# A change to a kernel

A Trainium2 kernel in raw Bass. Each change is traced through the code before it is run; then its result is given, and at the end why.

## The inputs

From the reference program:

~~~python
D_MODEL = 2048
BATCH = 1
SEQ = 256
DEPTH = 1
MIX_WIDTH = D_MODEL
ATT_HEADS = 8
ATT_HEAD_DIM = (MIX_WIDTH // 2) // ATT_HEADS
ATT_WIDTH = ATT_HEADS * ATT_HEAD_DIM
DILATED_CONFIGS = ((128, 1), (512, 4), (2048, 16))
RET_HEADS = 8
RET_V_DIM = (MIX_WIDTH - ATT_WIDTH) // RET_HEADS
RET_K_DIM = RET_V_DIM // 2
RET_QK_WIDTH = RET_HEADS * RET_K_DIM
RET_WIDTH = RET_HEADS * RET_V_DIM
RET_CHUNK = 128
IN_WIDTHS = (ATT_WIDTH, ATT_WIDTH, ATT_WIDTH, RET_QK_WIDTH, RET_QK_WIDTH, RET_WIDTH, RET_WIDTH)
IN_WIDTH = sum(IN_WIDTHS)
IN_SPLITS = tuple(int(i) for i in np.cumsum(IN_WIDTHS)[:-1])
D_FF = ((8 * D_MODEL // 3 + 255) // 256) * 256
N_ADA = 9
EPS = 1e-6
kernel_name = 'hybrid_dilated_attn_retention_macaron_adaln'
_drawn_inputs = setup_inputs
def setup_inputs(seed: int = 0) -> dict:
    key = jax.random.key(seed)
    ks = jax.random.split(key, 16)
    D = D_MODEL
    f32 = jnp.float32
    def nrm(k, shape, scale):
        return jax.random.normal(k, shape, f32) * scale
    def gain(k):
        return 1.0 + 0.01 * jax.random.normal(k, (DEPTH, D), f32)
    return {
        'x': jax.random.normal(ks[0], (BATCH, SEQ, D), f32),
        'c': jax.random.normal(ks[1], (BATCH, D), f32),
        'w_ada': nrm(ks[2], (DEPTH, D, N_ADA * D), 0.5 * D ** -0.5),
        'b_ada': nrm(ks[3], (DEPTH, N_ADA * D), 0.01),
        'g_ffn1': gain(ks[4]),
        'w1_gate': nrm(ks[5], (DEPTH, D, D_FF), D ** -0.5),
        'w1_up': nrm(ks[6], (DEPTH, D, D_FF), D ** -0.5),
        'w1_down': nrm(ks[7], (DEPTH, D_FF, D), D_FF ** -0.5),
        'g_mix': gain(ks[8]),
        'w_in': nrm(ks[9], (DEPTH, D, IN_WIDTH), D ** -0.5),
        'w_out': nrm(ks[10], (DEPTH, MIX_WIDTH, D), MIX_WIDTH ** -0.5),
        'g_ffn2': gain(ks[11]),
        'w2_gate': nrm(ks[12], (DEPTH, D, D_FF), D ** -0.5),
        'w2_up': nrm(ks[13], (DEPTH, D, D_FF), D ** -0.5),
        'w2_down': nrm(ks[14], (DEPTH, D_FF, D), D_FF ** -0.5),
        'g_final': 1.0 + 0.01 * jax.random.normal(ks[15], (D,), f32),
    }
def setup_inputs(seed=0):
    import zlib
    import numpy as np
    out = dict(_drawn_inputs(seed))
    spreads = {}
    factors = {'b_ada': 5.944, 'g_ffn1': 8.0, 'g_mix': 8.0, 'g_ffn2': 8.0, 'g_final': 5.49}
    for name, (base, spread) in spreads.items():
        noise = np.random.default_rng([zlib.crc32(name.encode()), seed]).standard_normal(out[name].shape)
        drawn = base * np.exp(spread * noise) if base else spread * noise
        out[name] = __import__('jax').numpy.asarray(drawn.astype(out[name].dtype))
    for name, factor in factors.items():
        out[name] = (out[name] * factor).astype(out[name].dtype)
    return out
~~~

## The kernel

This version passes the check below. Parts that the changes do not touch are left out, as marked.

~~~python
from contextlib import ExitStack
import numpy as np
import concourse.bass as bass
import concourse.mybir as mybir
F32 = mybir.dt.float32
F32R = mybir.dt.float32r
BF16 = mybir.dt.bfloat16
ALU = mybir.AluOpType
ACT = mybir.ActivationFunctionType
AX = mybir.AxisListType
P = 128
T = 256
D = 2048
DT = D // P
FF = 5632
GW = 512
NT = GW // P
KC = 2
CH = KC * GW
RING = 4
HEADS = 8
# ... lines 22 to 25 left out
RET_SCALE = DK ** -0.5
NEG = -1.0e30
BODIES = FF // GW
FA = 6
EARLY = 4
# ... lines 31 to 36 stand in the diff
    def __init__(self, kind, n, side, chunks, ahead=None, tile0=0, column=0, parted=0, early_side=None):
        self.kind, self.n, self.side, self.chunks, self.count = kind, n, side, list(chunks), len(chunks)
        self.first, self.last = self.chunks[0], self.chunks[-1]
        self.ahead, self.tile0, self.column = ahead, tile0, column
        self.parted, self.early_side = parted, early_side
GATE, UP, DOWN, IN, OUT = "gate", "up", "down", "in", "out"
def early_steps():
    sets = [(8, 9, 10, 11), (4, 5, 6, 7), (0, 1, 2, 3)]
    order = [(0, 0, 0), (0, 1, 0), (1, 0, 0), (0, 1, 1), (1, 1, 0), (1, 0, 1), (1, 1, 1), (1, 0, 2), (1, 1, 2),
             (2, 0, 0), (2, 0, 1), (2, 0, 2), (1, 1, 3), (2, 0, 3), (1, 1, 4), (2, 1, 0), (2, 1, 1), (2, 1, 2), (2, 1, 3)]
# ... lines 47 to 52 stand in the diff
    def add(kind, side, count, first, tile0=0, column=0, early=(), early_side=None):
        g = Group(kind, numbers[kind], side, [*early, *range(first, first + count)], held.get(side), tile0, column,
                  len(early), early_side)
        numbers[kind] += 1
        held[side] = g
        groups.append(g)
    at = len(STEPS)
    for i in range(3 * SET):
        early = [c for c, (g, _) in enumerate(STEPS) if g == i]
        if i < SET:
            add((GATE, UP)[i % 2], i, 0, 0, early=early)
            groups[-1].parted = 0
        else:
            add((GATE, UP)[i % 2], i % 2, SLICES - len(early), at, early=early, early_side=i % SET)
            at += SLICES - len(early)
    marks = {}
    for f in range(2):
        for first, bodies in ((FA if f == 0 else 0, FA), (FA, BODIES)):
            for b in range(first, bodies):
                add(GATE, 0, SLICES, at)
                add(UP, 1, SLICES, at + SLICES)
                at += 2 * SLICES
            tiles = (bodies - (0 if bodies == FA else FA)) * NT
            for q in range(4):
                add(DOWN, q % 2, tiles // KC, at, column=q)
                at += tiles // KC
        if f == 0:
            marks["in"] = at
            for i in range(MIX_IN // GW):
                add(IN, i % 2, SLICES, at, tile0=i * NT)
                at += SLICES
            marks["out"] = at
            for q in range(4):
                add(OUT, q % 2, SLICES, at, column=q)
# ... lines 87 to 90 left out
GROUPS, MARKS = plan()
WHOLE, PARTED, LATER = GROUPS[:SET], GROUPS[SET:3 * SET], GROUPS[SET:]
ASIDE = sorted(PARTED, key=lambda g: g.chunks[g.parted - 1])
OPEN_END = len(STEPS)
OPEN_W = OPEN_END - 4
CHUNKS = MARKS["end"]
# ... lines 97 to 102 stand in the diff
FREED = {q: max(i for i, (t, k, _) in enumerate(UNITS) if QUARTERS.index((t, k // 4)) == q - 4) + 1 for q in range(4, 8)}
HEADS_FROM = MARKS["in"] + 35
ROT_AT = (MARKS["in"] + 57, MARKS["in"] + 65)
RET_FROM = MARKS["in"] + 71
ADA_ORDER = ([16 * v + k for s in range(SLICES) for v in (1, 0) for k in (2 * s, 2 * s + 1)]
# ... lines 108 to 111 left out
for g in GROUPS:
    if g.kind == UP:
# ... lines 114 to 123 left out
ADA_LOW = sum(at <= LOW_UNTIL for at in ADA_AT)
def vector_done(v):
    return ADA_AT[max(i for i, m in enumerate(ADA_ORDER) if m // DT == v) - ADA_EARLY]
def schedule():
# ... lines 128 to 130 left out
    def boundary(n, res):
        c0 = NORM_AT[n] - TAIL + 1
        put(c0 - 10, ("warm_root", n))
        sums = [(("tail_residual", 2 * res + t), ("tail_squares", 2 * n + t), ("root", 2 * n + t), ("inverse", 2 * n + t))
# ... lines 135 to 148 left out
    for i, c in enumerate(ADA_AT):
        put(c, ("ada", ADA_EARLY + i))
    for layer, v in enumerate(GATES):
# ... lines 152 to 155 left out
    for g in GROUPS:
        e = g.last
        if g.kind == GATE:
            put(e, ("silu", g.n))
        elif g.kind == UP:
# ... lines 161 to 168 left out
        else:
            n = next((n for n, c in NORM_AT.items() if c - 4 * g.count < e <= c), None)
# ... lines 171 to 181 left out
    for i, g in enumerate(PARTED):
        put(g.ahead.last + (0 if g.kind == GATE else 2), ("restore", i))
# ... lines 184 to 191 left out
    for i, c in enumerate(ROT_AT):
# ... lines 193 to 216 left out
def ring():
    extra = {NORM_AT[n] + 1 + i: RING + i for n in (1, 2) for i in range(2)}
    slot, before, user, turn = [], [], {}, 0
    for c in range(CHUNKS):
        if c in extra:
            at = extra[c]
        else:
            at, turn = turn % RING, turn + 1
        slot.append(at)
        before.append(user.get(at))
        user[at] = c
# ... lines 228 to 234 stand in the diff
    for c in range(first, OPEN_W):
        order.append(("w", c))
        if pending is not None:
            order.append(("low", pending))
            pending = None
        while i < ADA_EARLY and (c - first) * (ADA_EARLY - 8) >= (i - 7) * (last - first):
            order.append(("ada", i))
            i += 1
            if i % 4 == 0:
                pending = i // 4 - 1
# ... lines 245 to 250 stand in the diff
EARLY_COLS = sum(n for _, n in TABLE[:2])
def tables():
    i = np.arange(P)
    part = {"ident": np.eye(P), "eps": np.full((P, 2), EPS)}
# ... lines 255 to 260 left out
    count = sum(((dist >= 0) & (dist <= window) & (dist % dilation == 0)).astype(float)
# ... lines 262 to 268 left out
def build(nc, x_in, c_in, w_ada, b_ada, gains_in, g_final, w_all, table_in_hbm, out_t):
    with ExitStack() as ctx:
        def sb(name, shape, dt=F32):
            return ctx.enter_context(nc.sbuf_tensor(name, shape, dt))
        def sem(name):
            return ctx.enter_context(nc.semaphore(name))
        gate_hbm = nc.dram_tensor("gate_rows", (3, D), F32).ap()
        HID_BYTES = FA * NT * 2 * T * 4
        assert HID_BYTES == (MIX_IN // P) * T * 4 == EARLY * D * 4 + DT * T * 4
        low = (nc.sbuf_base + 31) // 32 * 32
        sb("stationary", [P, HID_BYTES // 4])
        xsp = sb("x_split", [P, DT, 2 * T], F32R)
        whi = sb("w_hi", [P, RING, CH], F32R)
        wlo = sb("w_lo", [P, RING, CH], F32R)
        xs = sb("residual", [P, 2, D])
        raw = sb("w_raw", [P, RING, CH])
# ... lines 285 to 289 left out
        ada = sb("ada", [P, 9 * DT])
# ... lines 291 to 293 left out
        c_row = sb("cond_row", [P, D])
        gate_row = sb("gate_row", [P, D])
# ... lines 296 to 300 left out
        root = sb("root", [P, 2])
        rinv = sb("inverse_root", [P, 2])
# ... lines 303 to 310 left out
        late_at = (nc.sbuf_usable_end - LATE * D * 4) // 512 * 512
        assert nc.sbuf_base <= late_at, (nc.sbuf_base, late_at)
        araw = nc.alloc_sbuf_tensor_at("ada_raw", [P, LATE, D], F32, offset=late_at)
        whx = nc.alloc_sbuf_tensor_at("w_hi_ahead", [P, 2, CH], F32R, offset=late_at)
        wlx = nc.alloc_sbuf_tensor_at("w_lo_ahead", [P, 2, CH], F32R, offset=late_at + 2 * CH * 4)
        hid = nc.alloc_sbuf_tensor_at("hidden", [P, FA, 2, NT * T], F32R, offset=low)
        hid_plain = nc.alloc_sbuf_tensor_at("hidden_plain", [P, FA, 2, NT * T], F32, offset=low)
        proj = nc.alloc_sbuf_tensor_at("projections", [P, MIX_IN // P, T], F32, offset=low)
        proj_r = nc.alloc_sbuf_tensor_at("projections_split", [P, MIX_IN // P, T], F32R, offset=low)
        ada_early = nc.alloc_sbuf_tensor_at("ada_early", [P, EARLY, D], F32, offset=low)
        xnt = nc.alloc_sbuf_tensor_at("x_turned", [P, DT, T], F32, offset=low + EARLY * D * 4)
        ada_low = nc.alloc_sbuf_tensor_at("ada_raw_low", [P, LATE, D], F32, offset=low + EARLY * D * 4)
        ps = ctx.enter_context(nc.psum_tensor("banks", [P, 8, 512], F32))
        tb, at = {}, 0
        for name, n in TABLE:
            tb[name] = tab[:, at:at + n]
            at += n
        ident, eps, cos, sin = tb["ident"], tb["eps"], tb["cos"], tb["sin"]
        mask, count = tb["mask"], tb["count"]
# ... lines 330 to 335 stand in the diff
        set_aside = sem("set_aside")
        restored = sem("restored")
        table_in = sem("table_in")
        final_in = sem("final_in")
        x_in_sem = [sem(f"x_in{t}") for t in range(2)]
        raw_in = [sem(f"raw_in{i}") for i in range(RING)]
        early_in = [sem(f"early_in{i}") for i in range(EARLY)]
        ada_in = [sem(f"ada_in{i}") for i in range(LATE)]
        c_ready = sem("c_ready")
        hi_ready = sem("hi_ready")
        lo_ready = sem("lo_ready")
        w_free = sem("w_free")
        ada_step = sem("ada_step")
        gate_ready = sem("gate_ready")
        gate_out = sem("gate_out")
# ... lines 351 to 362 left out
        rinv_ready = sem("rinv_ready")
        half_done = sem("half_done")
        mod_hi = sem("mod_hi")
        gained = sem("gained")
        root_ready = sem("root_ready")
# ... lines 368 to 371 left out
        mod_f32 = sem("mod_f32")
        mod_ready = sem("mod_ready")
# ... lines 374 to 419 left out
        def group(kind, n):
            return next(g for g in GROUPS if g.kind == kind and g.n == n)
# ... lines 422 to 425 left out
        def w_parts(c):
            at = SLOT[c]
            return (whi[:, at, :], wlo[:, at, :]) if at < RING else (whx[:, at - RING, :], wlx[:, at - RING, :])
# ... lines 429 to 432 left out
        def xn_count(n, t, q):
            return 4 + 8 * (n - 1) + QUARTERS.index((t, q)) + 1
        def turned(u):
            t, k, count = UNITS[u]
            return ps[:, 4 + QUARTERS.index((t, k // 4)) % 4, k % 4 * P:(k % 4 + count) * P]
        def plain_unit(u):
            t, k, count = UNITS[u]
            at = 512 * (QUARTERS.index((t, k // 4)) % 2) + k % 4 * P
            return s3[:, at:at + count * P]
        def last_before(n, u):
            quarter = QUARTERS.index((UNITS[u][0], UNITS[u][1] // 4)) - 2
            if quarter < 0:
                return SLICES + NU * (n - 1)
            return SLICES + NU * (n - 1) + max(i for i, (t, k, _) in enumerate(UNITS) if QUARTERS.index((t, k // 4)) == quarter) + 1
        def plain(j):
            return s3[:, 512 * (j % 2):512 * (j % 2) + 512]
        def y_split(k):
            hi, lo = (AQ + k, AK + k) if k < HEADS else (RV + k - HEADS, RG + k - HEADS)
            return proj_r[:, hi, :], proj_r[:, lo, :]
# ... lines 452 to 463 left out
        RES_GROUPS = [g for g in GROUPS if g.kind in (DOWN, OUT)]
        IN_GROUPS = [g for g in GROUPS if g.kind == IN]
        @block.sync
        def _(sp):
# ... lines 468 to 478 stand in the diff
                else:
                    sp.wait_ge(mod_f32, SLICES)
                if i < ADA_EARLY + ADA_LOW:
                    place = ada_low
                else:
                    sp.wait_ge(restored, 4)
                    place = araw
                sp.dma_start(place[:, i % LATE, :], w_ada[i]).then_inc(ada_in[i % LATE], 16)
            def gate_store(layer):
                sp.wait_ge(gate_ready, layer + 1)
                sp.dma_start(gate_hbm[layer].rearrange("(p j) -> p j", j=DT), gate_col[:, :]).then_inc(gate_out, 16)
            def gate_load(layer):
                sp.wait_ge(gate_out, 16 * layer + 16)
                if layer == 0:
                    sp.wait_ge(restored, 6)
                else:
                    sp.wait_ge(res_free, (8, 12)[layer - 1])
                sp.dma_start(gate_row[:, :], gate_hbm[layer:layer + 1].to_broadcast([P, D])).then_inc(gate_in, 16)
            sp.dma_start(c_col[:, :], c_in).then_inc(c_in_sem, 16)
            early_tile(0)
            sp.dma_start(ada[:, :], b_ada).then_inc(const_in, 16)
            sp.dma_start(gain[:, :, :], gains_in).then_inc(const_in, 16)
            for t in range(2):
                sp.dma_start(xs[:, t, :], x_in[:, t, :]).then_inc(x_in_sem[t], 16)
            for i in range(1, EARLY):
                early_tile(i)
            for kind, n in OPENING:
                if kind == "ada" and n >= EARLY:
                    early_tile(n)
                elif kind == "w":
# ... lines 509 to 516 left out
            stores = {vector_done(v) + 8: layer for layer, v in enumerate(GATES)}
            loads = {max(vector_done(v) + 11, (0, MARKS["in"] + 8, MARKS["ffn2"] + 8)[layer]): layer
                     for layer, v in enumerate(GATES)}
            for i in range(LATE):
                late.setdefault(OPEN_W + 4 + 2 * i, []).insert(0, ADA_EARLY + i)
            for c in range(OPEN_W, CHUNKS):
                w_chunk(c)
                for i in late.get(c, ()):
                    if c - 12 in (NORM_AT[1], NORM_AT[2]):
                        sp.wait_ge(w_free, c - 12 + 3)
# ... lines 527 to 531 left out
                if c == PARTED[-1].last + 17:
                    sp.wait_ge(restored, 8)
                    sp.dma_start(tab[:, EARLY_COLS:], table_in_hbm[:, EARLY_COLS:]).then_inc(table_in, 16)
                if c == CHUNKS - 60:
                    sp.wait_ge(ada_step, 9 * DT)
                    sp.dma_start(c_row[:, :], g_final.to_broadcast([P, D])).then_inc(final_in, 16)
            for t in range(2):
                for q, made, count in ((2, out_dve, 1), (0, out_act, 1), (3, out_dve, 2), (1, out_act, 2)):
                    if (t, q) != (1, 1):
                        sp.wait_ge(made, 2 * t + count)
                        sp.dma_start(out_t[:, t, GW * q:GW * q + GW], xs[:, t, GW * q:GW * q + GW]).then_inc(out_stored, 16)
            sp.wait_ge(out_stored, 128)
        @block.scalar
        def _(act):
            def w_hi(c):
                act.wait_ge(raw_in[c % RING], 16 * (c // RING + 1))
                if BEFORE[c] is not None:
# ... lines 549 to 555 stand in the diff
            def restore(i):
                g = PARTED[i]
                act.wait_ge(set_aside, len(PARTED))
                if g.kind == GATE:
                    act.wait_ge(silu_ready, g.ahead.n + 1)
                else:
                    act.wait_ge(hid_f32, g.ahead.n + 1)
                nc.scalar.copy(ps[:, 2 * g.side:2 * g.side + 2, :], both(aside(i))).then_inc(restored, 1)
# ... lines 564 to 569 left out
            def move_hid(b, r):
# ... lines 571 to 574 left out
                for q in range(4):
                    ins = nc.scalar.copy(s3[32 * r:32 * r + 32, q * T:q * T + T],
# ... lines 577 to 579 left out
            def hid_high(b):
                act.wait_ge(hid_moved, b + 1)
                nc.scalar.copy(hid_parts(b)[0], moved()).then_inc(hid_hi, 1)
            def in_keep(i):
                g = IN_GROUPS[i]
                act.wait_ge(w_free, g.last + 1)
                for t in range(2):
                    ins = nc.scalar.copy(proj[:, g.tile0:g.tile0 + NT, t * P:t * P + P],
# ... lines 588 to 597 left out
            def tail_squares(m):
                n, t = m // 2, m % 2
                if (n, t) == (3, 1):
                    for i, (cut, into) in enumerate(zip(END_CUTS, (end_sum[:, :], ssq[:, 1, 3:4]))):
# ... lines 602 to 610 left out
            def take_root(m):
# ... lines 612 to 615 left out
                nc.scalar.activation(root[:, t:t + 1], ssq[:, t, 3:4], ACT.Sqrt, bias=part[:, t:t + 1],
                                     scale=1.0 / D).then_inc(root_ready, 1)
            def normed_first(q):
                if q >= 2:
                    act.wait_ge(xt_done, 2 * (q - 2) + 2)
                for t in range(2):
                    ins = nc.scalar.activation(xn_buf(t, q), xs[:, t, GW * q:GW * q + GW], ACT.Copy, scale=rinv[:, t:t + 1])
                ins.then_inc(xn_ready, 1)
            def keep_x(j):
                act.wait_ge(xt_done, j + 1)
                nc.scalar.copy(xnt[:, 2 * j:2 * j + 2, :], by_tile(j, 2)).then_inc(xt_kept, 1)
            def modulate_first(j):
                act.wait_ge(const_in, 32)
                act.wait_ge(scl_ready, j + 1)
                act.wait_ge(xt_kept, j + 1)
                if j >= 2:
                    act.wait_ge(mod_ready, j - 1)
# ... lines 633 to 640 stand in the diff
            def modulate(m):
                n, u = m
                t, k0, tiles = UNITS[u]
                act.wait_ge(scl_ready, SLICES + n)
                act.wait_ge(xt_done, unit_count((n, max(i for i, (half, k, _) in enumerate(UNITS) if (half, k // 4) == (t, k0 // 4)))))
                act.wait_ge(mod_ready, last_before(n, u))
                for i in range(tiles):
                    k = k0 + i
                    ins = nc.scalar.activation(plain_unit(u)[:, i * P:i * P + P], turned(u)[:, i * P:i * P + P], ACT.Identity,
                                               scale=scl[:, k:k + 1], bias=ada[:, 3 * n * DT + k:3 * n * DT + k + 1])
                ins.then_inc(mod_f32, 1)
            def final(t):
                act.wait_ge(rinv_ready, 6 + t)
                act.wait_ge(gained, 2)
                for q in range(2):
                    x = xs[:, t, GW * q:GW * q + GW]
                    nc.scalar.activation(x, x, ACT.Copy, scale=rinv[:, t:t + 1]).then_inc(out_act, 1)
# ... lines 658 to 660 left out
            def keep_qk(n):
                act.wait_ge(qk_turned, n + 1)
                if n >= HEADS:
                    act.wait_ge(cleared, 2)
                    q = ps[:, 7, 0:T]
                    for i in range(2):
                        rows = slice(DK * i, DK * i + DK)
                        nc.scalar.copy(alone(n - HEADS)[rows, i, :], q[rows, :])
                    nc.scalar.copy(proj[:, RK + n - HEADS, :], ps[:, 7, T:2 * T]).then_inc(qk_kept, 1)
                    return
                nc.scalar.copy(turned_pair(n), ps[:, 7, :].rearrange("p (n t) -> p n t", t=T)).then_inc(qk_kept, 1)
# ... lines 672 to 676 left out
            def keep_p(h):
# ... lines 678 to 680 left out
                nc.scalar.copy(att_buf(s1, h), ps[:, 5, 0:3 * P]).then_inc(pt_kept, 1)
            def att_hi(h):
                act.wait_ge(ao_done, h + 1)
                nc.scalar.copy(y_split(h)[0], ps[:, 6, 0:T]).then_inc(y_hi, 1)
            def keep_o(h):
                act.wait_ge(ro_done, h + 1)
                nc.scalar.copy(proj[:, RV + h, :], ps[:, 5, 0:T]).then_inc(ro_kept, 1)
            def std(half):
                act.wait_ge(var_ready, half + 1)
                c = slice(HEADS * half, HEADS * half + HEADS)
# ... lines 691 to 695 left out
            def ret_hi(p):
                act.wait_ge(y_turned, p + 1)
                nc.scalar.copy(y_pair(p)[0], by_tile(y_bank(p), 2)).then_inc(y_hi, 1)
            stage = {"silu": silu, "restore": restore, "move_hid": lambda m: move_hid(*m), "hid_hi": hid_high, "in_keep": in_keep, "squares": squares, "root": take_root,
# ... lines 700 to 707 left out
            nc.scalar.copy(c_row[:, 0:D // 2], ps[:, 4:6, :].rearrange("p b n -> p (b n)")).then_inc(c_ready, 1)
# ... lines 709 to 713 left out
            nc.scalar.activation(root[:, :], ssq[:, :, 0], ACT.Sqrt, bias=eps[:, 0:1], scale=1.0 / D).then_inc(root_ready, 1)
            act.wait_ge(rinv_ready, 1)
            normed_first(0)
            normed_first(1)
            keep_x(0)
# ... lines 719 to 725 stand in the diff
            normed_first(3)
            w_hi(2)
            keep_x(4)
            keep_x(5)
            w_hi(3)
# ... lines 731 to 733 left out
            for kind, n in OPENING:
                if kind == "scale" and n > 0:
                    pending = n
                elif kind == "w" and n >= RING:
                    for g in ASIDE:
                        if g.chunks[g.parted - 1] == n - RING:
                            set_group_aside(g)
                    w_hi(n)
# ... lines 742 to 744 left out
            for c in range(OPEN_W - RING, CHUNKS):
                if c + RING < CHUNKS:
                    w_hi(c + RING)
# ... lines 748 to 751 left out
        def _(dve):
            steps = [0]
            def then(ins):
                steps[0] += 1
                ins.then_inc(dve_step, 1)
                dve.wait_ge(dve_step, steps[0])
# ... lines 758 to 767 stand in the diff
                    src = (ada_low if i < ADA_EARLY + ADA_LOW else araw)[:, i % LATE, :]
                m = ADA_ORDER[i]
                if i > 0:
# ... lines 771 to 776 stand in the diff
                if layer > 0:
                    dve.wait_ge(gate_out, 16 * layer)
                nc.vector.tensor_scalar(gate_col[:, :], ada[:, v * DT:v * DT + DT], (0.5, 1.0, 0.5)[layer], None,
                                        ALU.mult).then_inc(gate_ready, 1)
            def mod_scale(n, tiles=slice(0, DT), done=None):
                v = 3 * n + 1
                dve.wait_ge(ada_step, max(i for i, m in enumerate(ADA_ORDER) if m // DT in (v, v - 1)) + 1 if n else done)
                nc.vector.scalar_tensor_tensor(out=scl[:, tiles], in0=ada[:, v * DT + tiles.start:v * DT + tiles.stop], scalar=1.0,
                                               in1=gain[:, n, tiles], op0=ALU.add, op1=ALU.mult).then_inc(scl_ready, 1)
            def product(b):
# ... lines 787 to 789 left out
                nc.vector.tensor_tensor(both(gate), both(gate), ps[:, 2 * g.side:2 * g.side + 2, :], ALU.mult).then_inc(hid_f32, 1)
# ... lines 791 to 794 left out
            def hid_low(b):
                dve.wait_ge(hid_hi, b + 1)
                hi, lo = hid_parts(b)
                nc.vector.tensor_tensor(lo, moved(), hi.bitcast(F32), ALU.subtract).then_inc(hid_ready, 1)
            def residual(r):
                g = RES_GROUPS[r]
                cols = slice(GW * g.column, GW * g.column + GW)
# ... lines 802 to 805 left out
                for t in range(2):
                    ins = nc.vector.tensor_tensor(s1[:, t * GW:t * GW + GW], ps[:, 2 * g.side + t, :], gate_row[:, cols],
                                                  ALU.mult)
                ins.then_inc(res_free, 1)
                dve.wait_ge(res_free, r + 1)
                for t in range(2):
                    nc.vector.tensor_tensor(xs[:, t, cols], xs[:, t, cols], s1[:, t * GW:t * GW + GW],
                                            ALU.add).then_inc(res_step, 1)
            def tail_residual(m):
# ... lines 815 to 819 left out
                cols = slice(GW * g.column, GW * g.column + GW)
# ... lines 821 to 826 left out
                ins = nc.vector.tensor_tensor(part_sum, ps[:, 2 * g.side + t, :], gate_row[:, cols], ALU.mult)
                if t == 0:
                    then(ins)
# ... lines 830 to 832 left out
                nc.vector.tensor_tensor(xs[:, t, cols], xs[:, t, cols], part_sum, ALU.add).then_inc(res_step, 1)
            def end_residual():
                g = RES_GROUPS[19]
                for i, (bank, cut) in enumerate(((2 * g.side + 1, slice(0, GW)), (END_BANK + 1, END_CUTS[1]))):
# ... lines 837 to 842 left out
                    then(nc.vector.tensor_tensor(part_sum, ps[:, bank, cut], gate_row[:, 3 * GW:][:, cut], ALU.mult))
                    nc.vector.tensor_tensor(x, x, part_sum, ALU.add).then_inc(res_step, 1)
                dve.wait_ge(sq_ready, 17)
                nc.vector.scalar_tensor_tensor(out=part[:, 1:2], in0=end_sum[:, :], scalar=1.0 / D, in1=part[:, 1:2],
                                               op0=ALU.mult, op1=ALU.add).then_inc(part_ready, 1)
            def partial(n):
                dve.wait_ge(sq_ready, 5 * n)
                then(nc.vector.tensor_reduce(total[:, :], ssq[:, :, 0:3], AX.X, ALU.add))
                nc.vector.tensor_scalar(part[:, :], total[:, :], 1.0 / D, EPS, ALU.mult, ALU.add).then_inc(part_ready, 1)
            def inverse(m):
                n, t = m // 2, m % 2
                dve.wait_ge(root_ready, 2 * n + t)
                ins = nc.vector.reciprocal(rinv[:, t:t + 1], root[:, t:t + 1])
                ins.then_inc(rinv_ready, 1)
                dve.wait_ge(rinv_ready, 2 * n + t)
            def final_gain(q):
                dve.wait_ge(sq_ready, 5 * 3 - 3 + q + 1)
                dve.wait_ge(final_in, 16)
                cols = slice(GW * q, GW * q + GW)
                for t in range(2):
                    ins = nc.vector.tensor_tensor(xs[:, t, cols], xs[:, t, cols], c_row[:, cols], ALU.mult)
                ins.then_inc(gained, 1)
            def final(t):
# ... lines 866 to 868 left out
                nc.vector.tensor_scalar(x, x, rinv[:, t:t + 1], None, ALU.mult).then_inc(out_dve, 1)
                x = xs[:, t, 3 * GW:]
                nc.vector.scalar_tensor_tensor(out=x, in0=x, scalar=rinv[:, t:t + 1], in1=c_row[:, 3 * GW:],
                                               op0=ALU.mult, op1=ALU.mult).then_inc(out_dve, 1)
            def normed(m):
                n, (t, q) = m[0], QUARTERS[m[1]]
                if q >= 2:
                    last = max(u for u, (half, k, _) in enumerate(UNITS) if half == t and k // 4 == q - 2)
                    dve.wait_ge(xt_done, unit_count((n, last)))
                nc.vector.tensor_scalar(xn_buf(t, q), xs[:, t, GW * q:GW * q + GW], rinv[:, t:t + 1], None,
# ... lines 879 to 889 stand in the diff
                t, k, tiles = UNITS[m[1]]
                y = plain_unit(m[1]).rearrange("p (n t) -> p n t", t=P)
                hi = xsp[:, k:k + tiles, t * P:t * P + P]
                lo = xsp[:, k:k + tiles, T + t * P:T + t * P + P]
                dve.wait_ge(mod_f32, unit_count(m))
                then(nc.vector.tensor_copy(hi, y))
                nc.vector.tensor_tensor(lo, y, hi.bitcast(F32), ALU.subtract).then_inc(mod_ready, 1)
            def mask_scores(h):
# ... lines 898 to 900 left out
                else:
                    dve.wait_ge(ada_step, ada_done(HEADS_FROM + 1))
                e = att_buf(s0, h)
                nc.vector.scalar_tensor_tensor(out=e, in0=ps[:, 4, 0:3 * P], scalar=ATT_SCALE, in1=mask,
                                               op0=ALU.mult, op1=ALU.add).then_inc(sc_masked, 1)
                dve.wait_ge(sc_masked, h + 1)
                nc.vector.tensor_reduce(mx[:, h % 2, 0:1], e[:, 0:P], AX.X, ALU.max)
                then(nc.vector.tensor_reduce(mx[:, h % 2, 1:2], e[:, P:3 * P], AX.X, ALU.max))
                nc.vector.tensor_scalar(nmx[:, h % 2, :], mx[:, h % 2, :], -1.0, None, ALU.mult).then_inc(max_ready, 1)
            def probs(h):
                dve.wait_ge(exp_ready, h + 1)
                e = att_buf(s0, h)
                cuts = (slice(0, P), slice(P, 3 * P))
                for b, cut in enumerate(cuts):
                    ins = nc.vector.tensor_tensor_reduce(e[:, cut], e[:, cut], count[:, cut], 1.0, 0.0, ALU.mult,
                                                         ALU.add, den[:, h % 2, b:b + 1])
                then(ins)
                then(nc.vector.reciprocal(rden[:, h % 2, :], den[:, h % 2, :]))
                for b, cut in enumerate(cuts):
                    ins = nc.vector.tensor_scalar(e[:, cut], e[:, cut], rden[:, h % 2, b:b + 1], None, ALU.mult)
                ins.then_inc(p_ready, 1)
            def att_lo(h):
                dve.wait_ge(y_hi, h + 1)
                hi, lo = y_split(h)
                nc.vector.tensor_tensor(lo, ps[:, 6, 0:T], hi.bitcast(F32), ALU.subtract).then_inc(y_ready, 1)
            def rotated(i):
# ... lines 927 to 934 left out
                nc.vector.tensor_tensor(u, x, everywhere(cos), ALU.mult)
                nc.vector.tensor_tensor(v[:, :, 0:T:2], x[:, :, 1:T:2], everywhere(sin[:, 0:T:2]), ALU.mult)
                then(nc.vector.tensor_tensor(v[:, :, 1:T:2], x[:, :, 0:T:2], everywhere(sin[:, 1:T:2]), ALU.mult))
                nc.vector.tensor_tensor(x, u, v, ALU.add).then_inc(rot_kept, 1)
            def clear(buf):
# ... lines 940 to 943 left out
                for p in range(2 * buf, 2 * buf + 2):
                    for i in range(2):
                        rows = slice(DK * (1 - i), DK * (1 - i) + DK)
                        ins = nc.vector.memset(alone(p)[rows, i, :], 0.0)
                ins.then_inc(cleared, 1)
            def decayed(h):
# ... lines 950 to 953 left out
                nc.vector.tensor_tensor(a[:, 0:T], ps[:, 4, 0:T], dec, ALU.mult)
                nc.vector.tensor_tensor(a[:, T:T + P], ps[:, 4, T:T + P], dec[:, 0:P], ALU.mult).then_inc(ra_kept, 1)
            def head_stats(h):
                dve.wait_ge(ro_kept, h + 1)
                nc.vector.bn_stats(stats[:, 0, :], proj[:, RV + h, 0:P])
                then(nc.vector.bn_stats(stats[:, 1, :], proj[:, RV + h, P:T]))
                nc.vector.bn_aggr(mv[:, 2 * h, :], stats[:, 0, :])
                then(nc.vector.bn_aggr(mv[:, 2 * h + 1, :], stats[:, 1, :]))
            def inverse_var(half):
                c = slice(HEADS * half, HEADS * half + HEADS)
                then(nc.vector.tensor_scalar(var[:, 0, c], mv[:, c, 1], EPS, None, ALU.add))
                nc.vector.reciprocal(var[:, 1, c], var[:, 0, c]).then_inc(var_ready, 1)
            def norm_o(h):
                dve.wait_ge(std_ready, h // 4 + 1)
                for t in range(2):
                    o, m = proj[:, RV + h, t * P:t * P + P], 2 * h + t
                    ins = nc.vector.tensor_scalar(o, o, mv[:, m, 0:1], var[:, 2, m:m + 1], ALU.subtract, ALU.mult)
                then(ins)
            def gated(h):
                dve.wait_ge(g_silu, h // 4 + 1)
                g = proj[:, RG + h, :]
                nc.vector.tensor_tensor(g, proj[:, RV + h, :], g, ALU.mult).then_inc(y_ret, 1)
            def ret_lo(p):
                dve.wait_ge(y_hi, HEADS + p + 1)
                hi, lo = y_pair(p)
                nc.vector.tensor_tensor(lo, by_tile(y_bank(p), 2), hi.bitcast(F32), ALU.subtract).then_inc(y_ready, 1)
            stage = {"ada": ada_tile, "gate_col": set_gate, "mod_scale": mod_scale, "product": product, "turn_hid": turn_hid, "hid_lo": hid_low,
                     "residual": residual, "tail_residual": tail_residual, "partial": partial, "inverse": inverse,
# ... lines 982 to 984 left out
            dve.wait_ge(c_turned, 2)
            nc.vector.tensor_copy(c_row[:, D // 2:], ps[:, 6:8, :].rearrange("p b n -> p (b n)")).then_inc(c_ready, 1)
            dve.wait_ge(c_ready, 2)
            dve.wait_ge(const_in, 32)
# ... lines 989 to 997 stand in the diff
                    mod_scale(0, slice(2 * n, 2 * n + 2), 4 * n + 4)
                else:
                    low_first(n)
            for c in range(OPEN_W - RING, CHUNKS):
# ... lines 1002 to 1004 left out
                if c + RING < CHUNKS:
                    w_lo(c + RING)
        @block.tensor
        def _(pe):
# ... lines 1009 to 1014 stand in the diff
                        x_hi, x_lo = x(k, t)
                        o = ps[:, bank + t, cols]
                        nc.tensor.matmul(o, x_hi, hi, start=(first and k == k0), stop=False, skip_group_check=True)
                        nc.tensor.matmul(o, x_hi, lo, start=False, stop=False, skip_group_check=True)
                        ins = nc.tensor.matmul(o, x_lo, hi, start=False, stop=(last and k == k0 + KC - 1), skip_group_check=True)
                if 1 in tokens and cols.stop == GW:
# ... lines 1021 to 1027 left out
            def mixed(k, t):
                hi, lo = y_split(k)
                return hi[:, t * P:t * P + P], lo[:, t * P:t * P + P]
            def banks_free(g):
                if g.kind == GATE:
                    pe.wait_ge(silu_ready, g.n + 1)
                elif g.kind == UP:
                    pe.wait_ge(hid_f32, g.n + 1)
                elif g.kind == IN:
                    pe.wait_ge(in_kept, g.n + 1)
                else:
                    pe.wait_ge(res_free, RES_GROUPS.index(g) + 1)
# ... lines 1040 to 1047 left out
            def turn_unit(n, u):
                t, k, tiles = UNITS[u]
                quarter = QUARTERS.index((t, k // 4))
                pe.wait_ge(xn_ready, xn_count(n, t, k // 4))
                if quarter >= 4:
                    pe.wait_ge(mod_f32, SLICES + NU * (n - 1) + FREED[quarter])
# ... lines 1054 to 1058 left out
            def turn_qk(n):
# ... lines 1060 to 1065 left out
                pair = turned_pair(n)
                for i in range(2):
                    for t in range(2):
                        ins = nc.tensor.transpose(ps[:, 7, i * T + t * P:i * T + t * P + P], pair[:, i, t * P:t * P + P], ident)
# ... lines 1070 to 1116 left out
            def turn_y(p):
# ... lines 1118 to 1120 left out
                elif p == 1:
# ... lines 1122 to 1125 left out
                    for t in range(2):
                        ins = nc.tensor.transpose(by_tile(y_bank(p), 2)[:, i, t * P:t * P + P],
                                                  proj[:, RG + 2 * p + i, t * P:t * P + P], ident)
                ins.then_inc(y_turned, 1)
            stage = {"turn_qk": turn_qk, "scores": scores, "turn_p": turn_p,
# ... lines 1131 to 1137 stand in the diff
                        done = (0, FA, None, BODIES, BODIES + FA)[before]
                        pe.wait_ge(hid_ready, done + i // 2 + 1)
                    return hidden
                elif g.kind == OUT:
                    if g.column == 0:
# ... lines 1143 to 1145 left out
            def chunk(g, i):
# ... lines 1147 to 1149 left out
                if g in PARTED and i == g.parted:
                    pe.wait_ge(restored, PARTED.index(g) + 1)
                elif begins and c < SET:
                    pe.wait_ge(xt_kept, 2 * side + 2)
                elif begins and c < OPEN_END:
# ... lines 1155 to 1161 stand in the diff
                        stage[name](n)
            def tail(g, n):
                for t, cols in [(0, slice(0, GW)), *([(1, c) for c in END_CUTS] if n == 3 else [(1, slice(0, GW))])]:
                    for i in range(g.count - TAIL, g.count):
                        if t == 0:
                            pe.wait_ge(lo_ready, g.chunks[i] + 1)
# ... lines 1168 to 1170 left out
                        apart = cols.start > 0
                        ins = product_chunk(g.first + i, hidden if g.kind == DOWN else mixed, KC * i,
                                            END_BANK if apart else 2 * g.side, apart and i == g.count - TAIL,
                                            i == g.count - 1, (t,), cols)
                    if t == 0 or cols.stop < GW:
                        ins.then_inc(half_done, 1)
            def head(g, n):
                banks_free(g.ahead)
                for t in range(2):
                    for i in range(TAIL):
                        if t == 0:
                            pe.wait_ge(lo_ready, g.first + i + 1)
                        if (t, 2 * i) in [unit[:2] for unit in UNITS]:
                            pe.wait_ge(mod_ready, unit_count((n, [unit[:2] for unit in UNITS].index((t, 2 * i)))))
                        product_chunk(g.first + i, halves(xsp), KC * i, 2 * g.side, i == 0, False, (t,))
# ... lines 1186 to 1198 left out
            for c, (g, i) in enumerate(STEPS):
                chunk(GROUPS[g], i)
# ... lines 1201 to 1204 left out
            for g in LATER:
# ... lines 1206 to 1212 left out
                for i in range(start, end):
                    if start == TAIL and i % 2 == 0:
                        pe.wait_ge(mod_ready, unit_count((norm, 7 if i == TAIL else NU - 1)))
# ... lines 1216 to 1218 left out
END_CUTS = (slice(0, GW // 2), slice(GW // 2, GW))
# ... lines 1220 to 1233 left out
        if g.kind in (GATE, UP):
# ... lines 1235 to 1275 left out
~~~

## The check

Each version is built for the chip and then run in the instruction-level simulator with its race detector on. The run must end, and the outputs must be finite and agree with the reference within bounds. A version can fail by a data race, a semaphore race, a deadlock, NaN or inf, wrong values, a read of memory that it has not written, or a refusal by the build. The simulator fills memory that was never written with NaN and refuses most reads of bytes that still belong to an earlier tile.

## Change 1, to the kernel above

~~~diff
--- before.py
+++ after.py
@@ -31,6 +31,7 @@
 LATE = 2
 SLICES = DT // KC
 SET = 4
+BY_TILE = (0, 1)
 GATES = (2, 5, 8)
 AQ, AK, AV, RQ, RK, RV, RG = 0, 8, 16, 24, 28, 32, 40
 class Group:
@@ -47,6 +48,7 @@
     order += [(2, half, s) for s in range(4, SLICES) for half in range(2)]
     return [(g, s) for n, half, s in order for g in sets[n][2 * half:2 * half + 2]]
 STEPS = early_steps()
+BY_TILE_FIRST = [next(step for step in STEPS if step[1] == j) for j in BY_TILE]
 def plan():
     groups, held = [], {}
     numbers = {GATE: 0, UP: 0, DOWN: 0, IN: 0, OUT: 0}
@@ -97,6 +99,7 @@
 NORM_AT = {1: MARKS["in"] - 1, 2: MARKS["ffn2"] - 1, 3: CHUNKS - 1}
 TAIL = 4
 WARM = 20
+HALVED = (1, 2, 3, 7)
 QUARTERS = ((0, 0), (0, 1), (1, 0), (1, 1), (0, 2), (1, 2), (0, 3), (1, 3))
 UNITS = ((0, 0, 2), (0, 2, 2), (0, 4, 4), (1, 0, 2), (1, 2, 2), (1, 4, 4), (0, 8, 4), (1, 8, 4), (0, 12, 4), (1, 12, 4))
 NU = len(UNITS)
@@ -228,7 +231,7 @@
     return slot, before
 SLOT, BEFORE = ring()
 def opening():
-    order = [("ada", 0), ("inverse", 0), ("ada", 1), ("ada", 2), ("ada", 3), ("scale", 0), ("w", 0), ("low", 0)]
+    order = [("ada", 0), ("ada", 1), ("ada", 2), ("ada", 3), ("scale", 0), ("w", 0), ("low", 0)]
     order += [("w", 1), ("ada", 4), ("w", 2), ("ada", 5), ("w", 3), ("ada", 6), ("w", 4), ("w", 5), ("ada", 7), ("scale", 1)]
     i, pending = 8, 1
     first, last = 6, OPEN_W - 2
@@ -245,6 +248,8 @@
                 order.append(("scale", pending))
     return order
 OPENING = opening()
+def early_count(i):
+    return sum(32 if j in HALVED else 16 for j in range(i % EARLY, i + 1, EARLY))
 def ada_done(c):
     return ADA_EARLY + sum(at <= c for at in ADA_AT)
 TABLE = [("ident", P), ("eps", 2), ("cos", T), ("sin", T), ("mask", 3 * P), ("count", 3 * P), ("decay", HEADS * T)]
@@ -330,6 +335,12 @@
         junk = s0[:, :].bitcast(BF16)
         c_in_sem = sem("c_in")
         ident_in = sem("ident_in")
+        first_in = sem("first_in")
+        first_hi = sem("first_hi")
+        first_lo = sem("first_lo")
+        tile_f32 = sem("tile_f32")
+        tile_hi = sem("tile_hi")
+        tile_ready = sem("tile_ready")
         const_in = sem("const_in")
         c_col_ready = sem("c_col_ready")
         c_turned = sem("c_turned")
@@ -468,11 +479,16 @@
             def w_chunk(c):
                 if c >= RING:
                     sp.wait_ge(lo_ready, c - RING + 1)
+                if c == 0:
+                    sp.dma_start(raw[:, 0, 0:GW], w_all[0, :, 0:GW]).then_inc(first_in, 16)
+                    sp.dma_start(raw[:, 0, GW:], w_all[0, :, GW:]).then_inc(raw_in[0], 16)
+                    return
                 sp.dma_start(raw[:, c % RING, :], w_all[c]).then_inc(raw_in[c % RING], 16)
             def early_tile(i):
                 if i >= EARLY:
                     sp.wait_ge(ada_step, i - EARLY + 1)
-                sp.dma_start(ada_early[:, i % EARLY, :], w_ada[i]).then_inc(early_in[i % EARLY], 16)
+                for cols in ((slice(0, D // 2), slice(D // 2, D)) if i in HALVED else (slice(0, D),)):
+                    sp.dma_start(ada_early[:, i % EARLY, cols], w_ada[i, :, cols]).then_inc(early_in[i % EARLY], 16)
             def late_tile(i):
                 if i - ADA_EARLY >= LATE:
                     sp.wait_ge(ada_step, i - LATE + 1)
@@ -549,7 +565,13 @@
                     act.wait_ge(w_free, BEFORE[c] + 1)
                 if SLOT[c] >= RING:
                     act.wait_ge(ada_step, ada_done(c))
+                if c == 0:
+                    nc.scalar.copy(whi[:, 0, GW:], raw[:, 0, GW:]).then_inc(hi_ready, 1)
+                    return
                 nc.scalar.copy(w_parts(c)[0], raw[:, c % RING, :]).then_inc(hi_ready, 1)
+            def w_hi_first():
+                act.wait_ge(first_in, 16)
+                nc.scalar.copy(whi[:, 0, 0:GW], raw[:, 0, 0:GW]).then_inc(first_hi, 1)
             def set_group_aside(g):
                 act.wait_ge(w_free, g.chunks[g.parted - 1] + 1)
                 nc.scalar.copy(both(aside(PARTED.index(g))), ps[:, 2 * g.early_side:2 * g.early_side + 2, :]).then_inc(set_aside, 1)
@@ -633,8 +655,12 @@
                 for t, k in enumerate((2 * j, 2 * j + 1)):
                     ins = nc.scalar.activation(plain(j)[:, t * T:t * T + T], xnt[:, k, :], ACT.Identity, scale=scl[:, k:k + 1],
                                                bias=ada[:, k:k + 1])
+                    if j in BY_TILE and t == 0:
+                        ins.then_inc(tile_f32, 1)
+                        if j == 0:
+                            w_hi(0)
                 ins.then_inc(mod_f32, 1)
-                if j < 2:
+                if j in BY_TILE:
                     return
                 act.wait_ge(mod_f32, j + 1)
                 nc.scalar.copy(xsp[:, 2 * j:2 * j + 2, 0:T], plain(j).rearrange("p (n t) -> p n t", t=T)).then_inc(mod_hi, 1)
@@ -719,7 +745,7 @@
             normed_first(2)
             keep_x(1)
             keep_x(2)
-            w_hi(0)
+            w_hi_first()
             modulate_first(0)
             w_hi(1)
             keep_x(3)
@@ -758,10 +784,15 @@
             def w_lo(c):
                 dve.wait_ge(hi_ready, c + 1)
                 hi, lo = w_parts(c)
-                nc.vector.tensor_tensor(lo, raw[:, c % RING, :], hi.bitcast(F32), ALU.subtract).then_inc(lo_ready, 1)
+                cols = slice(GW, CH) if c == 0 else slice(0, CH)
+                nc.vector.tensor_tensor(lo[:, cols], raw[:, c % RING, cols], hi[:, cols].bitcast(F32),
+                                        ALU.subtract).then_inc(lo_ready, 1)
             def ada_tile(i):
+                if i in HALVED:
+                    half_tile(i)
+                    return
                 if i < ADA_EARLY:
-                    dve.wait_ge(early_in[i % EARLY], 16 * (i // EARLY + 1))
+                    dve.wait_ge(early_in[i % EARLY], early_count(i))
                     src = ada_early[:, i % EARLY, :]
                 else:
                     dve.wait_ge(ada_in[i % LATE], 16 * ((i - ADA_EARLY) // LATE + 1))
@@ -771,6 +802,26 @@
                     dve.wait_ge(ada_step, i)
                 nc.vector.tensor_tensor_reduce(junk, src, c_row[:, :], 1.0, ada[:, m:m + 1], ALU.mult, ALU.add,
                                                ada[:, m:m + 1]).then_inc(ada_step, 1)
+            def half_tile(i):
+                m = ADA_ORDER[i]
+                dve.wait_ge(ada_step, i)
+                for h, cols in enumerate((slice(0, D // 2), slice(D // 2, D))):
+                    dve.wait_ge(early_in[i % EARLY], early_count(i) - 16 + 16 * h)
+                    ins = nc.vector.tensor_tensor_reduce(junk[:, cols], ada_early[:, i % EARLY, cols], c_row[:, cols], 1.0,
+                                                         ada[:, m:m + 1], ALU.mult, ALU.add, ada[:, m:m + 1])
+                    if h == 0:
+                        then(ins)
+                        if i == 1:
+                            inverse_first()
+                    else:
+                        ins.then_inc(ada_step, 1)
+            def inverse_first():
+                dve.wait_ge(root_ready, 1)
+                nc.vector.reciprocal(rinv[:, :], root[:, :]).then_inc(rinv_ready, 1)
+            def w_lo_first():
+                dve.wait_ge(first_hi, 1)
+                nc.vector.tensor_tensor(wlo[:, 0, 0:GW], raw[:, 0, 0:GW], whi[:, 0, 0:GW].bitcast(F32),
+                                        ALU.subtract).then_inc(first_lo, 1)
             def set_gate(layer):
                 v = GATES[layer]
                 dve.wait_ge(ada_step, max(i for i, m in enumerate(ADA_ORDER) if m // DT == v) + 1)
@@ -879,11 +930,20 @@
                                         ALU.mult).then_inc(xn_ready, 1)
             def low_first(j):
                 pair = xsp[:, 2 * j:2 * j + 2, :]
-                if j < 2:
-                    dve.wait_ge(mod_f32, j + 1)
-                    then(nc.vector.tensor_copy(pair[:, :, 0:T], plain(j).rearrange("p (n t) -> p n t", t=T)))
-                else:
-                    dve.wait_ge(mod_hi, j - 1)
+                if j in BY_TILE:
+                    for i in range(2):
+                        hi, lo, y = pair[:, i, 0:T], pair[:, i, T:2 * T], plain(j)[:, i * T:i * T + T]
+                        if i == 0:
+                            dve.wait_ge(tile_f32, j + 1)
+                        else:
+                            if j == 0:
+                                w_lo(0)
+                            dve.wait_ge(mod_f32, j + 1)
+                        nc.vector.tensor_copy(hi, y).then_inc(tile_hi, 1)
+                        dve.wait_ge(tile_hi, 2 * j + i + 1)
+                        nc.vector.tensor_tensor(lo, y, hi.bitcast(F32), ALU.subtract).then_inc((tile_ready, mod_ready)[i], 1)
+                    return
+                dve.wait_ge(mod_hi, j - 1)
                 nc.vector.tensor_tensor(pair[:, :, T:2 * T], plain(j).rearrange("p (n t) -> p n t", t=T),
                                         pair[:, :, 0:T].bitcast(F32), ALU.subtract).then_inc(mod_ready, 1)
             def split_x(m):
@@ -989,9 +1049,8 @@
             for kind, n in OPENING:
                 if kind == "ada":
                     ada_tile(n)
-                elif kind == "inverse":
-                    dve.wait_ge(root_ready, 1)
-                    nc.vector.reciprocal(rinv[:, :], root[:, :]).then_inc(rinv_ready, 1)
+                elif kind == "w" and n == 0:
+                    w_lo_first()
                 elif kind == "w":
                     w_lo(n)
                 elif kind == "scale":
@@ -1009,6 +1068,10 @@
             def product_chunk(c, x, k0, bank, first, last, tokens=(0, 1), cols=slice(0, GW)):
                 whole, rest = w_parts(c)
                 for k in range(k0, k0 + KC):
+                    if c == 0:
+                        pe.wait_ge((first_lo, lo_ready)[k - k0], 1)
+                    if k0 < KC * len(BY_TILE) and c < OPEN_END and STEPS[c] in BY_TILE_FIRST:
+                        pe.wait_ge((tile_ready, mod_ready)[k - k0], k0 // KC + 1)
                     at = (k - k0) * GW
                     hi, lo = whole[:, at:at + GW][:, cols], rest[:, at:at + GW][:, cols]
                     for t in tokens:
@@ -1131,7 +1194,8 @@
                      "attend": attend, "ret_scores": ret_scores, "ret_out": ret_out, "turn_y": turn_y}
             def operand(g, i):
                 if g in WHOLE or g in PARTED:
-                    pe.wait_ge(mod_ready, i + 1)
+                    if (GROUPS.index(g), i) not in BY_TILE_FIRST:
+                        pe.wait_ge(mod_ready, i + 1)
                 elif g.kind == DOWN:
                     if g.column == 0 and i % 2 == 0:
                         before = RES_GROUPS.index(g) // 4
@@ -1155,7 +1219,8 @@
                     pe.wait_ge(set_aside, max(n for n, a in enumerate(ASIDE) if a.early_side == side and a.chunks[a.parted - 1] < c) + 1)
                 elif begins:
                     banks_free(g.ahead)
-                pe.wait_ge(lo_ready, c + 1)
+                if c > 0:
+                    pe.wait_ge(lo_ready, c + 1)
                 product_chunk(c, operand(g, i), KC * i, 2 * side, begins, i == g.count - 1)
                 for name, n in SCHEDULE.get(c, ()):
                     if name in stage:
~~~

### Trace

1. The hunks in order.
- Constants: `BY_TILE = (0, 1)`, `HALVED = (1, 2, 3, 7)` and `BY_TILE_FIRST`.
- `opening()`: drops `("inverse", 0)`. `early_count(i)` is added.
- Semaphores: `first_in`, `first_hi`, `first_lo`, `tile_f32`, `tile_hi`, `tile_ready`.
- SP: chunk 0 becomes two DMAs into `raw[:, 0, :]`, on `first_in` and `raw_in[0]`. Halved early tiles become two DMAs into one `ada_early` slot, both on `early_in[i % EARLY]`.
- ACT: `w_hi(0)` copies columns GW on, `w_hi_first` copies 0:GW, and `modulate_first` signals `tile_f32` and calls `w_hi(0)` inside its loop.
- DVE: `w_lo(0)` is cut, `w_lo_first` is new, `half_tile` splits the reduction, `inverse_first` moves into tile 1, and `low_first` splits per tile.
- PE: `product_chunk` waits per k; `operand` and `chunk` skip some waits.

2. `BY_TILE_FIRST`. The first order entry (0,0,0) with `sets[0][0:2]` gives STEPS[0] = (8,0) and STEPS[1] = (9,0). Entries (0,1,0) and (1,0,0) give c = 2 to 5, all slice 0. Entry (0,1,1) gives c = 6, (10,1). The list is therefore [(8,0),(10,1)]. Group 10's early chunks are slices 0 and 1, so local `i` equals the slice, and `(GROUPS.index(g), i)` names the same two steps in `operand`.

3. Can PE read chunk 0 or x too early? At c = 0, k = 0 it waits `first_lo` 1 and `tile_ready` 1. `w_lo_first` waited `first_hi`, so both `whi` and `wlo` columns 0:GW are complete. At k = 1 it waits `lo_ready` 1 and `mod_ready` 1, and `w_lo(0)` waited `hi_ready` 1. At c = 6, k0 = 2, the waits are `tile_ready` 2 and `mod_ready` 2. At c = 1 the ordinary `mod_ready` 1 and `lo_ready` 2 remain. These are covered.

4. Counts in `low_first`. `tile_hi` is waited at `2 * j + i + 1` = 1, 2, 3, 4, one increment before each. `tile_f32` reaches j + 1 from one increment per j. `mod_ready` still rises once per j, since only i = 1 selects it. For j = 2 the wait is `mod_hi` 1, raised once by ACT's j = 2 copy. `modulate_first(2)` rewrites `plain(0)` after `mod_ready` 1. That increment is on the last of four DVE readers of `plain(0)`, and the skill's PSUM page calls VectorE's queue strict FIFO. Nothing disagrees.

5. Could the interleaved order deadlock? ACT order: `w_hi_first`, first activation of j = 0, `w_hi(0)`, second activation, `w_hi(1)`. DVE order: `w_lo_first`, tile 0 (`tile_f32` 1), `w_lo(0)` (`hi_ready` 1), tile 1 (`mod_f32` 1), `w_lo(1)`. Each wait names something ACT issues without needing a later DVE step. SP issues w0, w1, ada4 (`ada_step` 1), w2, ada5, w3, ada6, and only then w4 with `lo_ready` 1. DVE reaches `ada_tile(4)` after `w_lo(1)`, whose DMA is already issued. No cycle shows in the printed lines.

6. Reuse of `raw` slot 0. Chunk 4's DMA waits `lo_ready` 1, raised by `w_lo(0)`, which follows `w_lo_first` on DVE; that one had waited `first_hi`. `raw_in[0]` holds 16 from the second half of chunk 0, then 32 from chunk 4, matching `16 * (c // RING + 1)`. The first half is on its own `first_in`, so each of these waits has a single DMA behind it.

7. `inverse_first`. It waits `root_ready` 1, raised by the printed Sqrt, and increments `rinv_ready` once, as the removed branch did. ACT's `rinv_ready` 1 wait sits just before `normed_first(0)`. DVE reaches the call after the first half of tile 1, which needs `c_row`, tile 0's `ada_step` and DMAs. The later count `2 * n + t` is unchanged.

8. `early_count`. Slot 1: tile 1 gives 32, tile 5 gives 48, tile 9 gives 64. Slot 2: tile 2 gives 32, tile 6 gives 48. Slot 3: tile 3 gives 32, tile 7 gives 64. Slot 0: 16, 32, and so on. The totals match what SP issues. Tile 5's DMA waits `ada_step` 2 and tile 7's waits `ada_step` 4, so reuse of a slot follows complete consumption.

9. The half wait itself. For tile 1, SP runs `sp.dma_start(ada_early[:, i % EARLY, cols], w_ada[i, :, cols]).then_inc(early_in[i % EARLY], 16)` for columns 0:1024 and then 1024:2048, with no wait between them. Both are in flight on `early_in[1]`, from 0 to 32. DVE then runs `dve.wait_ge(early_in[i % EARLY], early_count(i) - 16 + 16 * h)`. With h = 0 this is 32 − 16 + 0 = 16, and the reduction reads `ada_early[:, 1, 0:1024]`. Does 16 mean that the first half has landed?

10. The skill's DMA page says that a DMA's 16 is sixteen separate +1 writes from engines that finish independently, that completion is not FIFO per issuing engine, and that two DMAs in flight on one semaphore let the later one's increments fill the earlier one's count. Each half spans 128 partitions, so each uses 16 engines. A value of 16 can be, for example, eight engines done with both halves and eight done with neither; the second DMA's increments can meet the wait. Then 64 partitions of the first half would still be stale.

11. Does another line separate the halves? `dve.wait_ge(ada_step, i)` is about the previous tile. The wait on `c_ready` concerns `c_row`. SP's only waits in `early_tile` precede both halves, and for i < 4 there are none. Nothing closes it for tile 1. Tiles 2 and 3 repeat it at 16. Tile 7 repeats it on `early_in[3]`: base 32, wait 48, two DMAs in flight. The h = 1 waits (32, 32, 32, 64) are full counts and sound. Other shared semaphores such as `const_in` are waited only at the total, 32.

12. Operands and the rest of `half_tile`. The `[P, 1024]` slices of `junk`, `ada_early` and `c_row` agree in shape. The second half reads `ada[:, m:m + 1]` after `then(ins)` has waited on `dve_step`. The first half's read of `ada` follows `dve.wait_ge(ada_step, i)`. These are ordered.

13. Weighing. All new handshakes hold except the intermediate wait on `early_in` with two DMAs outstanding. It is present structurally from tile 1, the second instruction group on DVE, and is a wait that different increments can meet. A stale read of `ada_early` would be its consequence, so the semaphore race ranks first. The remaining doubt is whether the checker treats two DMAs of one SP queue as ordered in completion; the skill says that they are not. The forecast is a semaphore race on `early_in[1]`.

Verdict before the run: it fails with a semaphore race (chance of passing: 17 in 100).

### Result

The version failed with a semaphore race.

~~~text
SemaphoreRace: DVE (I-4806) waits for semaphore $122 early_in1 >= 16, which can be met by SP (I-68) (incremented it to 16) and also by SP (I-69) (incremented it to 32): on hardware the wait may pass after either.
~~~

## Trying a fix

Steps 9 to 11 found this: DVE I-4806 is tile 1's first-half wait, `early_in1 >= 16`, while SP I-68 and I-69 are its two halves, raising it to 16 and 32. Tiles 2, 3 and 7 repeat the slip. Each first half needs a semaphore apart from its second.

~~~diff
--- before.py
+++ after.py
@@ -250,5 +250,5 @@
 OPENING = opening()
 def early_count(i):
-    return sum(32 if j in HALVED else 16 for j in range(i % EARLY, i + 1, EARLY))
+    return 16 * (i // EARLY + 1)
 def ada_done(c):
     return ADA_EARLY + sum(at <= c for at in ADA_AT)
@@ -352,4 +352,5 @@
         raw_in = [sem(f"raw_in{i}") for i in range(RING)]
         early_in = [sem(f"early_in{i}") for i in range(EARLY)]
+        early_half = {i: sem(f"early_half{i}") for i in range(1, EARLY)}
         ada_in = [sem(f"ada_in{i}") for i in range(LATE)]
         c_ready = sem("c_ready")
@@ -489,5 +490,6 @@
                     sp.wait_ge(ada_step, i - EARLY + 1)
                 for cols in ((slice(0, D // 2), slice(D // 2, D)) if i in HALVED else (slice(0, D),)):
-                    sp.dma_start(ada_early[:, i % EARLY, cols], w_ada[i, :, cols]).then_inc(early_in[i % EARLY], 16)
+                    landed = early_half if cols.stop < D else early_in
+                    sp.dma_start(ada_early[:, i % EARLY, cols], w_ada[i, :, cols]).then_inc(landed[i % EARLY], 16)
             def late_tile(i):
                 if i - ADA_EARLY >= LATE:
@@ -807,5 +809,5 @@
                 dve.wait_ge(ada_step, i)
                 for h, cols in enumerate((slice(0, D // 2), slice(D // 2, D))):
-                    dve.wait_ge(early_in[i % EARLY], early_count(i) - 16 + 16 * h)
+                    dve.wait_ge((early_half, early_in)[h][i % EARLY], early_count(i))
                     ins = nc.vector.tensor_tensor_reduce(junk[:, cols], ada_early[:, i % EARLY, cols], c_row[:, cols], 1.0,
                                                          ada[:, m:m + 1], ALU.mult, ALU.add, ada[:, m:m + 1])
~~~

Each half now has its own semaphore, and a slot's next DMA follows `ada_step`, after both waits. `early_in` gains 16 per tile. `early_half` reaches 16 for tiles 1, 2 and 3, and 32 for tile 7, which follows tile 3 in slot 3, so `early_count` fits both. Three more semaphores are taken. The larger risk is a second fault in the interleaved first chunk, though its printed handshakes hold. Chance of passing: 88 in 100.

The patched version passed the check.

The run confirms that the split semaphores close the race and that no other fault stops this version; it was not run on a chip. The patch cures the fault and keeps both halves and their early start, at the cost of three semaphores. `early_count` fits `early_half` only because tile 3 is halved as well as tile 7: a `HALVED` with 7 and without 3 would wait for 32 where 16 arrive. No other printed place needs mending.

## Why change 1 failed

The deciding rule is the Trainium skill's DMA page: a DMA's 16 is made of single increments from engines that finish independently, so only the total of all DMAs in flight on a semaphore shows that one of them has landed. Before the change each early tile was one DMA, waited for at its full count, and `ada_step` held back the next DMA of the slot. A chip would be harmed too: by that page the reduction could read stale partitions.

The trace in hindsight. Steps 9 to 11 decided it, and their arithmetic holds: 16 of 32 for tile 1, and 48 from a base of 32 for tile 7. At 8 partitions to an engine, the eight engines that have finished neither half give the 64 stale partitions of step 10's example. The result settles step 13's doubt for these two halves: the checker does not take their increments of `early_in1` as ordered, although both DMAs are on one SP queue. The clearances in steps 3 to 7 agree with the patched version, which keeps those handshakes and passed. Step 5 rests partly on left-out SP lines. The same waits on tiles 2, 3 and 7 went unreported, likely because the run stopped at the first; the patched version has none of them.

To carry over. When one DMA is split in two so that a consumer can start on the first part, check whether both parts increment one semaphore while in flight; a wait below their combined total does not prove that the first part has landed, so give each part its own semaphore, or have the issuing engine wait for the first part before it issues the second.
